# A change to a kernel

A Trainium2 kernel in raw Bass. Each change is traced through the code before it is run; then its result is given, and at the end why.

## The inputs

From the reference program:

~~~python
D_MODEL = 1024
BATCH = 1
SEQ = 512
DEPTH = 2
CHUNK = 64
Q_BLOCK = 128
EPS = 1e-6
MLA_HEADS = 6
MLA_Q_RANK = 256
MLA_KV_RANK = 128
MLA_NOPE = 64
MLA_ROPE = 32
MLA_V = 64
ROPE_THETA = 10000.0
DIFF_HEADS = 6
DIFF_QK = 32
DIFF_V = 2 * DIFF_QK
CH_HEADS = 4
CH_HD = 64
CH_LEFT = 8
CH_BAND = (CH_LEFT + 1) * CHUNK
REL_MAX = 256
N_REL = REL_MAX + CHUNK
MLA_WIDTH = MLA_HEADS * MLA_V
DIFF_WIDTH = DIFF_HEADS * DIFF_V
CH_WIDTH = CH_HEADS * CH_HD
MIX_WIDTH = MLA_WIDTH + DIFF_WIDTH + CH_WIDTH
IN_MLA = MLA_Q_RANK + MLA_KV_RANK + MLA_ROPE
IN_DIFF = 2 * DIFF_HEADS * 2 * DIFF_QK + DIFF_HEADS * DIFF_V
IN_CH = 3 * CH_WIDTH
IN_WIDTH = IN_MLA + IN_DIFF + IN_CH
D_FF = 2816
CONV_W = 3
HEAD_DIM = 64
ROT_DIM = HEAD_DIM // 4
ROPE_THETA_2 = 500000.0
A_Q_HEADS = 8
A_KV_HEADS = 2
A_WINDOW = 128
B_GROUPS = ((128, 1), (512, 4), (2048, 16))
N_B_GROUPS = 3
B_HEADS_PER_GROUP = 4
D_FF_2 = 4 * D_MODEL
PLE_DIM = 256
N_BRANCHES = 2
LN_EPS = 1e-5
B_W = B_HEADS * HEAD_DIM
def setup_inputs(seed=0):
    out = dict(first_inputs(seed))
    for name, value in second_inputs(seed + 1).items():
        if name != "x":
            out[name + "_2"] = value
    return out
def setup_inputs(seed=0):
    import zlib
    import numpy as np
    out = dict(_drawn_inputs(seed))
    spreads = {}
    factors = {'attn_norm': 3.848,
     'mla_q_norm': 8.0,
     'mla_kv_norm': 5.795,
     'diff_norm': 24.944,
     'mla_out_norm': 23.451,
     'chunk_out_norm': 26.044,
     'ffn_norm': 7.211,
     'ffn_conv_b': 6.729,
     'final_norm': 82.061,
     'b_gate_2': 114.825,
     'a_sink_2': 200.0,
     'b_ple_gate_2': 5.865}
    for name, (base, spread) in spreads.items():
        noise = np.random.default_rng([zlib.crc32(name.encode()), seed]).standard_normal(out[name].shape)
        drawn = base * np.exp(spread * noise) if base else spread * noise
        out[name] = __import__('jax').numpy.asarray(drawn.astype(out[name].dtype))
    for name, factor in factors.items():
        out[name] = (out[name] * factor).astype(out[name].dtype)
    return out
~~~

## The kernel

This version passes the check below. Parts that the changes do not touch are left out, as marked.

~~~python
import math
from contextlib import ExitStack
import numpy as np
import concourse.bass as bass
from concourse import mybir
F32 = mybir.dt.float32
F32R = mybir.dt.float32r
I32 = mybir.dt.int32
U8 = mybir.dt.uint8
ALU = mybir.AluOpType
ACT = mybir.ActivationFunctionType
AX = mybir.AxisListType
P = 128
S = 512
NTB = S // P
D = 1024
NC_ = D // P
L = 2
# ... lines 19 to 25 left out
CH_H, CH_HD, CHUNK, REL_MAX = 4, 64, 64, 256
# ... lines 27 to 48 left out
N_ALL = _at
N_COLS = COL["b_gate", 0]
K1 = dict(mask=0, ident=512, halves=640, ones=642, inv=643, sign=644, qs=645)
N_K1 = 648
K2 = dict(wa=0, w0=384, w1=768, w2=896, cos=1024, sin=1536, own=2048, avg=2560, eps=2561, avg0=2563)
# ... lines 54 to 83 left out
        self.base, self.oc, self.qb, self.first, self.last = base, oc, qb, first, last
        self.more = more
def build(nc, xt, weights, cols, k1, k2, relb, pos_row, pos_col, pt, out):
    ctx = ExitStack()
    with ctx:
        sem = lambda n: ctx.enter_context(nc.semaphore(n))
# ... lines 90 to 108 left out
        sq = [place(f"sq{i}", [P, S], F32, take(KB2)) for i in range(4)]
        rx = place("rx", [P, S], F32, take(KB2))
        tmp = [place(f"tmp{i}", [P, S], F32, take(KB2)) for i in range(3)]
# ... lines 112 to 117 left out
        bias = place("bias", [P, CH_H, S], F32, tab_at)
# ... lines 119 to 121 left out
        kc2 = place("kc2", [P, N_K2 + N_ALL - N_COLS], F32, tab_at)
# ... lines 123 to 127 left out
        own = start + size - own_at
# ... lines 129 to 149 left out
        O1f = carve(own_at, own_at + own)
# ... lines 151 to 167 left out
        O2 = carve(own_at, own_at + own)
# ... lines 169 to 176 left out
        O2m = carve(v2_at, own_at + own)
# ... lines 178 to 182 left out
        O2p = carve(own_at, own_at + own)
# ... lines 184 to 186 left out
        pes = [O2p(f"pes{i}", [P, S]) for i in range(NC_)]
        ps = ctx.enter_context(nc.psum_tensor("ps", [P, 8, 512], F32))
# ... lines 189 to 193 left out
        acc, acc_sq, shift_by, mean_of = ps[:, 7, :], ps[:, 5, :], ps[:, 6, :], ps[:, 7, :]
# ... lines 195 to 199 left out
        var = small[:, 80:112].rearrange("p (t w) -> p t w", w=8)
        sdv = small[:, 112:144].rearrange("p (t w) -> p t w", w=8)
        rst = small[:, 144:176].rearrange("p (t w) -> p t w", w=8)
# ... lines 203 to 208 left out
        rstx = small[:, 288:292]
        spare = small[0:1, 300:301]
        ident = kc1[:, K1["ident"]:K1["ident"] + P]
        ones = kc1[:, K1["ones"]:K1["ones"] + 1]
        halves = kc1[:, K1["halves"]:K1["halves"] + 2]
# ... lines 214 to 221 stand in the diff
                return col[:, c:c + 1]
            c += N_K2 - N_COLS
            return kc2[:, c:c + 1]
        w_loaded = [sem(f"w_loaded{i}") for i in range(RING)]
        w_hi_in = [sem(f"w_hi_in{i}") for i in range(RING)]
# ... lines 227 to 231 left out
        x_in = [sem(f"x_in{c}") for c in range(NC_)]
        out_done = sem("out_done")
        par_in = sem("par_in")
        pos_in = sem("pos_in")
        aux_in = sem("aux_in")
# ... lines 237 to 244 stand in the diff
        lo_ready = sem("lo_ready")
        sq_ready = sem("sq_ready")
        sq_used = sem("sq_used")
# ... lines 248 to 254 stand in the diff
        rs_ready = sem("rs_ready")
        rinv_ready = sem("rinv_ready")
        on_ready = sem("on_ready")
        out_squared = sem("out_squared")
        out_summed = sem("out_summed")
# ... lines 260 to 262 left out
        bc_ready = sem("bc_ready")
# ... lines 264 to 298 left out
        def tasks_1(b, l):
# ... lines 300 to 313 left out
            for h, qb in ((2 * i + j, qb) for i in range(CH_H // 2) for qb in range(NTB) for j in range(2)):
# ... lines 315 to 317 left out
                    c_.append(Task([(cq[b][h // 2][r, qb * P:(qb + 1) * P], ck[b][h // 2][r, 0:n])], n, "norm", CH_HD ** -0.5,
                                   [vc[:, kb, h * 64:h * 64 + 64] for kb in range(qb + 1)],
                                   0, None, qb, False, False, add=bias[:, h, S - n:S], after=after,
# ... lines 321 to 442 left out
        def _(pool):
# ... lines 444 to 447 left out
            def low_half(s, i):
                pool.wait_ge(w_loaded[s], i * 16 + 16)
                pool.wait_ge(w_hi_in[s], i * 16 + 16)
                nc.gpsimd.tensor_tensor(wlo[s][:, :], raw[s][:, :], whi[s][:, :].bitcast(F32),
                                        ALU.subtract).then_inc(w_split, 1)
# ... lines 453 to 459 left out
            with pool.Fori(1, N_UNITS // RING) as i:
                load_high(0, i)
                low_half(RING - 1, i - 1)
                for s in range(1, RING):
# ... lines 464 to 469 stand in the diff
            def product(out_ap, w, xx, first, last, need):
                if need is not None:
                    pe.wait_ge(lo_ready, need)
                nc.tensor.matmul(out_ap, w[0], xx[0], start=first, stop=False)
                nc.tensor.matmul(out_ap, w[1], xx[0], start=False, stop=False)
                return nc.tensor.matmul(out_ap, w[0], xx[1], start=False, stop=last)
            def tile(slot, bank, off, step, m, src, kcs, need, wait_unit=None, wait_free=None):
# ... lines 477 to 480 left out
                for n, kc in enumerate(kcs):
# ... lines 482 to 545 left out
            def sums():
                for tb in range(NTB):
                    last = nc.tensor.matmul(ps[:, 4 + tb, 0:1], rx[:, tb * P:(tb + 1) * P], ones, start=True, stop=True)
                last.then_inc(sum_done, 1)
            def first_sums():
                bank = BANK[q.tile]
                pe.wait_ge(sq_used, q.sq)
# ... lines 553 to 556 left out
                last.then_inc(sum_done, 1)
                q.tile += 1
            def first_spread():
                pe.wait_ge(rs_ready, q.norm + 1)
                if USE[q.tile]:
                    pe.wait_ge(d_free[BANK[q.tile]], USE[q.tile])
                spread(BANK[q.tile], wide(0)).then_inc(bc_ready, 1)
                q.tile += 1
                q.norm += 1
            def input_norm():
# ... lines 567 to 569 left out
                pe.wait_ge(sq_used, q.sq)
                sums()
            def input_spread(copied=1):
                pe.wait_ge(rs_ready, q.norm + 1)
                spread(4, wide(0)).then_inc(bc_ready, 1)
# ... lines 575 to 633 left out
                        for tile_n in t.more.get("after", ()):
# ... lines 635 to 728 left out
            for l in range(L):
# ... lines 730 to 764 left out
                def fill(it):
                    bank = BANK[q.tile]
                    if it == AT_STATS:
                        pe.wait_ge(d_free[bank], USE[q.tile])
                        pe.wait_ge(sq_ready, q.sq + 3)
                        for tb in range(NTB):
                            for c in range(3):
                                last = nc.tensor.matmul(ps[:, bank, 2 * tb + c // 2:2 * tb + c // 2 + 1],
                                                        sq[(q.sq + c) % 4][:, tb * P:(tb + 1) * P], ones,
                                                        start=(c != 1), stop=(c != 0))
                        last.then_inc(sq_used, 3)
# ... lines 776 to 783 left out
                    elif it == AT_SPREAD:
                        pe.wait_ge(rs_ready, q.norm + 1)
# ... lines 786 to 788 left out
                        last.then_inc(bc_ready, 1)
                        q.norm += 1
# ... lines 791 to 812 left out
                for i, g in enumerate(FF1_GROUPS):
# ... lines 814 to 822 left out
                    q.chunk += g
                    dense(8, A, g, fneed, g - 2)
            def embed(pneed, js):
                for j in js:
                    tile(q.unit % 4, BANK[q.tile], j * P, 4 * P, P, (phi, plo), (0, 1), pneed, q.unit + 1,
# ... lines 828 to 842 stand in the diff
                if pneed is not None:
                    embed(pneed, [1, 2, 3])
                else:
                    keep_busy(1, kc2[:, K2["cos"]:K2["cos"] + S])
# ... lines 847 to 875 stand in the diff
                dense(5, A, NC_, need)
                values((2, 2, 2, 2), 384, A, need, natural)
                values((2, 2, 2, 2), 512, A, need, by4)
                quarters(FILL[0], A)
                all_read()
# ... lines 881 to 883 left out
                for tb in range(NTB):
# ... lines 885 to 887 left out
                    for r in range(4):
                        last = nc.tensor.matmul(nat[:, tb, :, :].rearrange("p s (g h) -> p s g h", g=2),
                                                kc2[k, K2["own"] + r * P:K2["own"] + (r + 1) * P], md[k, r, :, 1:3, :],
# ... lines 891 to 931 left out
                pneed = q.chunk
                q.chunk += 2
                layer_norm(pneed)
                need = q.chunk
                q.chunk += NC_
                for g in range(FF2_GROUPS):
                    if g == FF2_GROUPS - 1:
                        dense(4, A, NC_)
                        embed(pneed, range(4))
                        dense(4, A, NC_)
                    dense(8, A, NC_, need)
                    fneed = q.chunk
                    q.chunk += 8
                    if g < FF2_GROUPS - 1:
                        dense(8, B, NC_, fneed, NC_ - 2)
                    else:
# ... lines 948 to 954 stand in the diff
            q = Seq()
            V = nc.vector
            step = [0]
            def link(ins):
# ... lines 959 to 961 left out
            def tile_ready(last=True):
# ... lines 963 to 965 left out
                else:
                    dve.wait_ge(part_done, q.part + 1)
                    q.part += 1
# ... lines 969 to 972 left out
            def low(src, dst, i):
                dve.wait_ge(hi_ready, q.chunk + 1)
                V.tensor_tensor(dst[1][:, i, :], src, dst[0][:, i, :].bitcast(F32), ALU.subtract).then_inc(lo_ready, 1)
                q.chunk += 1
            def produce(n, val, dst, at=0, where=None):
                where = where or (lambda i, k: tmp[k % 2][:, :])
# ... lines 979 to 987 left out
            def add_square(c, n=NC_):
                q.sq += 1
                dve.wait_ge(sq_ready, q.sq)
                to, so_far = (rx[:, :] if n < NC_ - 1 or c == n - 1 else acc), (rx[:, :] if n < NC_ - 1 else acc)
                if c == 1:
                    V.tensor_tensor(to, sq[(q.sq - 2) % 4][:, :], sq[(q.sq - 1) % 4][:, :], ALU.add).then_inc(sq_used, 2)
                elif c > 1:
                    dve.wait_ge(sq_used, q.sq - 1)
                    V.tensor_tensor(to, so_far, sq[(q.sq - 1) % 4][:, :], ALU.add).then_inc(sq_used, 1)
            def add_x(c):
                if 0 < c < NC_ - 1:
                    if c > 1:
                        dve.wait_ge(x_summed, q.mu)
                    V.tensor_tensor(rx[:, :] if c == NC_ - 2 else acc, x[:, 0, :] if c == 1 else acc, x[:, c, :],
                                    ALU.add).then_inc(x_summed, 1)
                    q.mu += 1
            def prep_low(c, gain, dst):
                dve.wait_ge(hi_ready, q.chunk + 1)
                V.scalar_tensor_tensor(out=dst[1][:, c, :], in0=x[:, c, :], scalar=gain(c), in1=dst[0][:, c, :].bitcast(F32),
                                       op0=ALU.mult, op1=ALU.subtract).then_inc(lo_ready, 1)
                q.chunk += 1
            def factors(ranges, n_cols, eps, n_chunks, times=None):
                if n_chunks:
                    q.sq += n_chunks
                    dve.wait_ge(sq_used, q.sq)
                else:
                    q.sums += 1
                    dve.wait_ge(sum_done, q.sums)
                for k, (c0, c1, n) in enumerate(ranges):
                    ins = V.tensor_scalar(var[:, :, c0:c1], ps[:, 4:8, c0:c1], 1.0 / n, eps, ALU.mult, ALU.add)
# ... lines 1018 to 1020 left out
                if times is None:
                    V.reciprocal(rst[:, :, 0:n_cols], sdv[:, :, 0:n_cols]).then_inc(rs_ready, 1)
                else:
                    link(V.reciprocal(rst[:, :, 0:n_cols], sdv[:, :, 0:n_cols]))
                    V.tensor_scalar(rst[:, :, times[0]:times[1]], rst[:, :, times[0]:times[1]], times[2], None,
                                    ALU.mult).then_inc(rs_ready, 1)
# ... lines 1027 to 1029 left out
            def attention_1(ts, slots, lam, side):
# ... lines 1031 to 1047 left out
                for it in range(n + 4):
# ... lines 1049 to 1071 left out
                    if 1 <= it <= n:
                        t = ts[it - 1]
                        V.reciprocal(rinv(t.more["ss"]), rsum(t.s0)).then_inc(rinv_ready, 1)
# ... lines 1075 to 1082 left out
            def attention(l, ts, slots, side):
                n = len(ts)
                for it in range(n + 4):
# ... lines 1086 to 1097 left out
                    if 1 <= it <= n and ts[it - 1].kind == "sink":
# ... lines 1099 to 1101 left out
                        V.reciprocal(rinv2(s), rsum(s)).then_inc(ri_ready, 1)
# ... lines 1103 to 1121 left out
            def distances():
# ... lines 1123 to 1127 left out
                for qb in range(NTB):
                    off, n = P * (qb * (qb + 1) // 2), P * (qb + 1)
                    V.tensor_scalar(dist[:, off:off + n], posf[:, 0:n], pci[:, qb:qb + 1], None, ALU.subtract).then_inc(tab_ready, 1)
# ... lines 1131 to 1158 left out
            def rope_96_turn(t):
# ... lines 1160 to 1163 left out
                V.tensor_tensor(tmp[2][R, :], tmp[2][R, :], sin1[R, :], ALU.mult).then_inc(rope_turned, 1)
            def rope_96_add(t):
# ... lines 1166 to 1168 left out
                V.tensor_tensor(t[R, :], t[R, :], tmp[2][R, :], ALU.add).then_inc(rope_done, 1)
# ... lines 1170 to 1176 left out
            for l in range(L):
# ... lines 1178 to 1185 left out
                dve.wait_ge(sum_done, q.sums)
# ... lines 1187 to 1191 left out
                V.reciprocal(rst[:, :, 0:1], sdv[:, :, 0:1]).then_inc(rs_ready, 1)
                q.norm += 1
                dve.wait_ge(rs_ready, q.norm)
                V.tensor_copy(rstx, rst[:, :, 0]).then_inc(tab_ready, 1)
# ... lines 1196 to 1199 left out
                V.reduce_sum(lamt[:, 0:2], tmp[2][:, 0:64].rearrange("p (a d) -> p a d", a=2), axis=AX.X).then_inc(tab_ready, 1)
# ... lines 1201 to 1242 left out
                def side(it):
# ... lines 1244 to 1254 left out
                    if it == AT_STATS + 1:
                        q.sq += 3
                        dve.wait_ge(sq_used, q.sq)
                        sums = ps[:, bank_of("stats"), 0:8].rearrange("p (t w) -> p t w", w=2)
                        V.tensor_scalar(var[:, :, 0:1], sums[:, :, 0:1], 1.0 / 256, EPS, ALU.mult, ALU.add).then_inc(var_ready, 1)
                        V.tensor_scalar(var[:, :, 1:2], sums[:, :, 1:2], 1.0 / 128, EPS, ALU.mult, ALU.add).then_inc(freed("stats"), 1)
# ... lines 1261 to 1263 left out
                    elif it == AT_STATS + 2:
                        q.sd += 1
                        dve.wait_ge(sd_ready, q.sd)
                        V.reciprocal(rst[:, :, 0:2], sdv[:, :, 0:2]).then_inc(rs_ready, 1)
                        q.norm += 1
                    elif it == AT_SPREAD + 1:
                        dve.wait_ge(bc_ready, q.norm)
# ... lines 1271 to 1281 left out
                    if ITEM_AT.get(it - 1, " ")[0] == "Q":
# ... lines 1283 to 1285 left out
                        else:
                            dve.wait_ge(part_done, q.part + list(ITEM_AT).index(it - 1) + 1)
# ... lines 1288 to 1310 left out
                def low_turned(c):
                    dve.wait_ge(hi_ready, q.chunk + 1)
                    V.scalar_tensor_tensor(out=A[1][:, c, :], in0=ps[:, C_BANK[c], :], scalar=gains[c],
                                           in1=A[0][:, c, :].bitcast(F32), op0=ALU.mult, op1=ALU.subtract).then_inc(lo_ready, 1)
# ... lines 1315 to 1326 left out
                q.part += len(ITEM_AT) - 1
# ... lines 1328 to 1334 left out
                V.reciprocal(fac[:, 28:32], fac[:, 28:32]).then_inc(fac_ready, 1)
# ... lines 1336 to 1348 left out
                for g in FF1_GROUPS:
# ... lines 1350 to 1369 left out
                        low(o, A, c)
                    ff += g
                    if ff < FF1_C:
                        residual()
                    elif l + 1 < L:
# ... lines 1375 to 1388 stand in the diff
            A, B = (hi[0], lo[0]), (hi[1], lo[1])
            cos2, sin2 = kc2[:, K2["cos"]:K2["cos"] + S], kc2[:, K2["sin"]:K2["sin"] + S]
            def shifted(c):
                if c == 0:
                    q.ln += 1
                    dve.wait_ge(shift_ready, q.ln)
                V.tensor_tensor(x[:, c, :], x[:, c, :], shift_by, ALU.subtract).then_inc(x_shifted, 1)
                q.x += 1
                if c < NC_ - 1:
# ... lines 1398 to 1401 left out
                    if c == 1:
                        V.tensor_tensor(acc_sq, sq[(q.sq - 2) % 4][:, :], sq[(q.sq - 1) % 4][:, :], ALU.add).then_inc(sq_used, 2)
                    elif c > 1:
                        dve.wait_ge(sq_used, q.sq - 1)
                        V.tensor_tensor(tmp[2][:, :] if c == NC_ - 2 else acc_sq, acc_sq, sq[(q.sq - 1) % 4][:, :],
                                        ALU.add).then_inc(sq_used, 1)
            def layer_norm(l, which, last):
                g_, b_ = f"ln{which}_g", f"ln{which}_b"
                q.sq += 1
                q.mean += 1
                x0 = NC_ * (q.mean - 1)
                def center(c):
# ... lines 1414 to 1429 stand in the diff
                for i in range(NC_ + 1):
                    if i < NC_:
                        if i >= 2:
# ... lines 1433 to 1439 stand in the diff
                    if i and not last:
                        dve.wait_ge(hi_ready, q.chunk + 1)
# ... lines 1442 to 1448 stand in the diff
                    dve.wait_ge(x_back, q.back)
            dve.wait_ge(aux_in, 32 + 16 * L)
            for l in range(L):
                def rope_tile(dst, r):
                    tile_ready()
# ... lines 1454 to 1456 left out
                    link(V.tensor_tensor(tmp[0][:, :], ps[:, bank, :], sin2, ALU.mult))
                    V.tensor_tensor(tmp[2][:, :], ps[:, bank, :], cos2, ALU.mult).then_inc(free(), 1)
                    link(V.stream_shuffle(tmp[1][:, :], tmp[0][:, :], swap8))
                    to, a_, b_ = dst[:, :], tmp[2][:, :], tmp[1][:, :]
# ... lines 1461 to 1464 left out
                def stack_low(src, high, low, r, n_high):
                    dve.wait_ge(stack_hi, n_high)
                    to = (low, low) if low is not None else (high,)
                    for dst, rows in zip(to, (other(r), r)):
                        V.tensor_tensor(dst[rows, :], src[r, :], high[r, :].bitcast(F32), ALU.subtract).then_inc(stack_lo, 1)
# ... lines 1470 to 1475 left out
                for n in range(2):
                    (part,), r, _, need = head_2(l, n)
                    stack_low(*part, r, need)
                q.unit += 8
                def dilated(it):
                    for k, kind in enumerate(FILL_KIND):
# ... lines 1482 to 1488 left out
                    if 2 <= n < A_QH + 12 and it % 4 in (0, 1):
                        parts, r, ropes, need = head_2(l, n)
                        if it % 4 < len(parts):
                            dve.wait_ge(rope_done, ropes)
                            stack_low(*parts[it % 4], r, need - len(parts) + it % 4 if len(parts) > 1 else need)
# ... lines 1494 to 1505 left out
                V.tensor_tensor(by_g(e_w), by_g(ws[:, :, 0, :, :]), low_m.to_broadcast([P, 8, 4, 3]),
                                ALU.subtract).then_inc(wexp_in, 1)
# ... lines 1508 to 1510 left out
                link(V.reciprocal(z_w, sum_w))
# ... lines 1512 to 1520 left out
                for c in range(NC_):
                    dve.wait_ge(lo_ready, q.chunk - 1)
                    o, parts = fv[q.val % 2], (tmp[0][:, :], ps[:, 5, :])
                    for k in range(2):
                        dve.wait_ge(gate_ready, 2 * NC_ * l + 2 * c + k + 1)
                        tile_ready(last=(k == 1))
                        V.tensor_tensor(parts[k], gate_s[2 * c + k][:, :], ps[:, BANK[q.tile], :], ALU.mult).then_inc(free(), 1)
                    for k in (2, 1):
                        dve.wait_ge(d_free[BANK[q.tile - k]], USE[q.tile - k] + 1)
                    V.tensor_tensor(o, parts[0], parts[1], ALU.add).then_inc(val_ready, 1)
                    q.val += 1
                    low(o, B, c)
                dve.wait_ge(aux_in, 32 + 16 * (L + 1) + 16 * l)
# ... lines 1534 to 1547 left out
                def gated_embedding():
                    for r in range(2):
                        if r:
                            q.tile += 4
                            q.unit += 1
                            q.part += 3
                        for j in range(4):
# ... lines 1555 to 1557 left out
                            link(V.tensor_tensor(ps[:, bank, :], ps[:, bank, :], pes[c][:, :], ALU.mult))
# ... lines 1559 to 1580 left out
                layer_norm(l, 2, l == L - 1)
        @block.scalar
        def _(act):
# ... lines 1584 to 1590 left out
            def high(src, dst, i, **kw):
                A_(dst[0][:, i, :], src, ACT.Identity if kw else ACT.Copy, **kw).then_inc(hi_ready, 1)
            def split_high(n, dst, at=0, where=None):
                where = where or (lambda i, k: tmp[k % 2][:, :])
# ... lines 1595 to 1598 left out
            def square(src):
                if q.sq >= 4:
                    act.wait_ge(sq_used, q.sq - 3)
                A_(sq[q.sq % 4][:, :], src, ACT.Square).then_inc(sq_ready, 1)
# ... lines 1603 to 1606 left out
            def prep(gain, dst, ready=True):
                for c in range(NC_):
# ... lines 1609 to 1612 left out
                    A_(dst[0][:, c, :], x[:, c, :], ACT.Copy, scale=gain(c)).then_inc(hi_ready, 1)
                for c in range(NC_):
                    square(x[:, c, :])
            def root(n_cols):
                q.var += 1
                act.wait_ge(var_ready, q.var)
# ... lines 1619 to 1626 stand in the diff
                    q.unit += 1
                else:
                    act.wait_ge(part_done, q.part + 1)
                    q.part += 1
            def free():
# ... lines 1632 to 1634 left out
            def take_values(dst, n_units, n, at, scale=None, rope=False):
                q.unit += n_units
                act.wait_ge(w_used, q.unit)
                for tb in range(NTB):
                    kw = {"scale": rstx[:, tb:tb + 1]} if scale else {}
                    if rope:
                        A_(krn[:, tb, :], ps[:, 4 + tb, n - 64:n + 32], ACT.Copy, **kw)
                    A_(dst[:, tb, at:at + n], ps[:, 4 + tb, 0:n], ACT.Copy, **kw).then_inc(v_free, 1)
            def attention_1(ts, slots, side):
                n = len(ts)
                for it in range(n + 3):
                    if it < n:
                        t, pb = ts[it], slots(it)[0]
                        for m in range(len(t.maps)):
# ... lines 1649 to 1651 left out
                            A_(p_ap, p_ap, ACT.Exp, bias=ngm(s), scale=-1.0, accum_out=rsum(s)).then_inc(exp_done, 1)
                            q.s += 1
                    if 0 <= it - 2 < n:
# ... lines 1655 to 1658 left out
                        A_(slots(i)[1][t.id % 2][:, 0:t.n], ps[:, T_BANK_1, 0:t.n], ACT.Copy).then_inc(pt_ready, 1)
                    side(it)
                q.on += n
            def attention(ts, slots, stacks, side):
                n = len(ts)
                for it in range(n + 3):
                    if it < n:
                        t, s = ts[it], ts[it].s0
                        act.wait_ge(s_free, s + 1)
                        if t.kind == "sink":
                            q.sink += 1
                            act.wait_ge(ngm_ready, q.sink)
                            A_(esk(s), t.more["sink"], ACT.Exp, bias=ngm(s))
                        p_ap = slots(it)[0][it % 4][:, 0:t.n]
                        A_(p_ap, p_ap, ACT.Exp, bias=t.more.get("m", ngm(s)), scale=-1.0,
# ... lines 1674 to 1676 left out
                    if 0 <= it - 2 < n:
# ... lines 1678 to 1681 left out
                        A_(slots(i)[1][t.id % 2][:, 0:t.n], ps[:, TO_BANK[i % 3], 0:t.n], ACT.Copy).then_inc(pt_ready, 1)
# ... lines 1683 to 1685 left out
            act.dma_start(bias[:, 0:2, :], relb[0][:, 0:2, :]).then_inc(aux_in, 16)
            act.dma_start(bias[:, 2:4, :], relb[0][:, 2:4, :]).then_inc(aux_in, 16)
            R = slice(64, 96)
            tabs = 0
            kr = tmp[1]
            for l in range(L):
# ... lines 1692 to 1703 left out
                A_(sdv[:, :, 0:1], var[:, :, 0:1], ACT.Sqrt).then_inc(sd_ready, 1)
                q.tile += 1
                q.norm += 1
                act.wait_ge(bc_ready, q.norm)
                A_(rx[:, :], ps[:, BANK[q.tile], :], ACT.Copy).then_inc(free(), 1)
# ... lines 1709 to 1723 left out
                def high_turned(c):
                    q.chunks += 1
                    act.wait_ge(chunk_turned, q.chunks)
                    A_(A[0][:, c, :], ps[:, C_BANK[c], :], ACT.Copy, scale=gains[c]).then_inc(hi_ready, 1)
                def side(it):
                    if it in SQUARE_AT:
                        k, n_out = SQUARE_AT[it]
                        if k == 0:
                            act.wait_ge(sq_used, q.sq)
# ... lines 1733 to 1735 left out
                        A_(square_of(l).rearrange("p (q c) -> p q c", q=NTB), to_square(l)[k],
                           ACT.Square).then_inc(out_squared, 1)
# ... lines 1738 to 1744 left out
                    elif it == AT_SPREAD + 2:
# ... lines 1746 to 1751 left out
                        q.norm += 1
                    if it - 1 in ITEM_AT:
                        name = ITEM_AT[it - 1]
                        kind, j, bank = name[0], int(name[1]), bank_of(name)
                        if name != LAST_ITEM:
                            q.part += 1
                        if kind in "KV":
                            act.wait_ge(part_done, q.part)
                        if kind == "K":
                            A_(mk[b][2 * j][0:64, :], ps[0:64, bank, :], ACT.Copy)
                            A_(mk[b][2 * j + 1][0:64, :], ps[64:128, bank, :], ACT.Copy).then_inc(freed(name), 1)
                        elif kind == "V":
                            A_(vm[:, j, :], ps[:, bank, 0:384], ACT.Copy).then_inc(freed(name), 1)
                    if it == AT_FACTOR:
                        q.var += 1
                        act.wait_ge(var_ready, q.var)
                        A_(fac[:, 0:28], fac[:, 0:28], ACT.Sqrt).then_inc(sd_ready, 1)
# ... lines 1769 to 1772 left out
                    if it in (AT_KR + 2, AT_KR + 4):
                        if it == AT_KR + 2:
                            act.wait_ge(rope_done, l + 1)
                        for h in ((0, 1), (2, 3, 4, 5))[it == AT_KR + 4]:
                            A_(mk[b][h][64:128, :], kr[64:128, :], ACT.Copy).then_inc(kcopy, 1)
# ... lines 1778 to 1780 left out
                if l + 1 < L:
                    act.dma_start(bias[:, :, :], relb[l + 1]).then_inc(aux_in, 16)
                else:
                    act.dma_start(kc2[:, :], k2).then_inc(aux_in, 16)
                for b_ in (2, 3):
                    act.wait_ge(d_free[b_], q.freed(b_))
                q.var += 1
                act.wait_ge(var_ready, q.var)
                A_(fac[:, 28:32], fac[:, 28:32], ACT.Sqrt).then_inc(sd_ready, 1)
# ... lines 1790 to 1794 left out
                root(1)
                q.norm += 1
                act.wait_ge(bc_ready, q.norm)
                A_(rx[:, :], ps[:, 4, :], ACT.Copy).then_inc(r_ready, 1)
                ff = 0
                for g in FF1_GROUPS:
                    for c in range(g):
                        fc = ff + c
                        for k in range(2):
# ... lines 1804 to 1807 left out
                            A_(cv[k], hb[k][:, 2:S + 2], ACT.Identity, bias=pcol("conv", l, 3 * 44 + j),
# ... lines 1809 to 1815 left out
                    q.unit += 8
            for c in range(NC_):
                if c == NC_ - 1:
                    root_table()
                x_written(c)
# ... lines 1821 to 1827 stand in the diff
            def square_shifted(c):
                q.x += 1
                act.wait_ge(x_shifted, q.x)
                square(x[:, c, :])
            def embedded(j):
                tile_ready(last=(j % 4 == 3))
                A_(pes[j][:, :], ps[:, BANK[q.tile], :], ACT.Copy).then_inc(free(), 1)
            def layer_norm(l, which, last):
# ... lines 1836 to 1845 stand in the diff
                    q.val += 1
                    act.wait_ge(val_ready, q.val)
                    src = tmp[(q.val - 1) % 2][:, :]
                    if not last:
                        high(src, A, c, bias=pcol(b_, l, c))
                    A_(x[:, c, :], src, ACT.Identity, bias=pcol(b_, l, c)).then_inc(o_done if last else x_back, 1)
                    if which == 1 and c in (1, 2, 3):
                        embedded(c)
            for l in range(L):
                q.tile += 5
                q.unit += 5
                act.wait_ge(rope_done, L + 17 * l + 5)
                def stack_high(src, high, low, r):
                    for rows in (r, other(r)) if low is not None else (r,):
                        A_(high[rows, :], src[r, :], ACT.Copy).then_inc(stack_hi, 1)
                for kv in range(A_KVH):
                    stack_high(ak, stack[2 * kv], stack[2 * kv + 1], slice(64 * kv, 64 * kv + 64))
                for n in range(2):
                    (part,), r, _, _ = head_2(l, n)
                    stack_high(*part, r)
                take_values(v2, 4, 384, 0)
                take_values(v2, 4, 512, 384)
                def gate(j):
                    tile_ready()
                    A_(gate_s[j][:, :], ps[:, BANK[q.tile], :], ACT.Identity,
                       bias=pcol("b_gate", l, 8 * (j % 2) + j // 2)).then_inc(free(), 1)
                def gates(it):
                    for k, kind in enumerate(FILL_KIND):
# ... lines 1874 to 1878 left out
                def stacks(it):
                    n = (it + 5) // 4
                    if it % 4 == 3 and n < A_QH + 12:
                        parts, r, ropes, _ = head_2(l, n)
                        act.wait_ge(rope_done, ropes)
                        for src, high, low in parts:
                            A_(high[r, :], src[r, :], ACT.Copy).then_inc(stack_hi, 1)
                    elif it % 4 == 0 and A_QH <= it // 4 + 1 < A_QH + 12:
                        parts, r, _, _ = head_2(l, it // 4 + 1)
                        src, high, _ = parts[1]
                        A_(high[other(r), :], src[r, :], ACT.Copy).then_inc(stack_hi, 1)
# ... lines 1890 to 1907 left out
                for c in range(NC_):
# ... lines 1909 to 1913 left out
                    q.part += 1
                    split_high(1, B, c, where=lambda i, k: fv[k % 2])
                act.dma_start(praw[:, :, :], pt[l]).then_inc(aux_in, 16)
                act.wait_ge(aux_in, 32 + 16 * (L + 1) + 16 * l)
# ... lines 1918 to 1925 left out
                for g in range(FF2_GROUPS):
                    if g == FF2_GROUPS - 1:
                        for r in range(2):
# ... lines 1929 to 1931 left out
                            for j in range(4):
                                bank = ps[:, BANK[q.tile], :]
                                tile_ready()
                                A_(bank, bank, ACT.Sigmoid, bias=pcol("b_ple", l, 4 * r + j)).then_inc(sig_ready, 1)
# ... lines 1936 to 2097 left out
~~~

## The check

Each version is built for the chip and then run in the instruction-level simulator with its race detector on. The run must end, and the outputs must be finite and agree with the reference within bounds. A version can fail by a data race, a semaphore race, a deadlock, NaN or inf, wrong values, a read of memory that it has not written, or a refusal by the build. The simulator fills memory that was never written with NaN and refuses most reads of bytes that still belong to an earlier tile. The race detector takes semaphore waits and drains, with what follows from them, as order. Queue order serves between TensorE's matmuls and transposes, except in the row-tile case below; on another engine it does not order a compute instruction's write after an earlier compute instruction's read, whatever the distance. It also counts as data races, when nothing orders them, two engines on one PSUM bank and 32-partition quadrant, reads included; two matmuls from different row tiles of one tiling mode into one bank and quadrant; and two Pool instructions in which different Q7 cores both read or both write the same 16 partitions, the cores being counted from each operand's start partition. A wait on an engine's compute instruction covers its earlier compute instructions. Most reads of SBUF or PSUM bytes last written under another tensor's name are refused, padding included.

## Change 1, to the kernel above

~~~diff
--- before.py
+++ after.py
@@ -214,8 +214,10 @@
         one_avg = kc2[:, K2["avg"]:K2["avg"] + 1]
         avg = one_avg.to_broadcast([P, P])
         avg_first = kc2[:, K2["avg0"]:K2["avg0"] + 1].to_broadcast([P, P])
-        eps_of = lambda k: kc2[0:1, K2["eps"] + k:K2["eps"] + k + 1]
-        root_row = tmp[2][0:1, :]
+        eps_of = lambda k: kc2[:, K2["eps"] + k:K2["eps"] + k + 1]
+        mean_col, msq_col = ps[:, 5, 0:NTB], ps[:, 4, 0:NTB]
+        mean_sq, var_col, sd_col = var[:, :, 1], var[:, :, 0], sdv[:, :, 0]
+        mean_copy, LAST_OWN = pes[0], 4
         def pcol(name, layer, j):
             c = COL[name, layer] + j
             if c < N_COLS:
@@ -237,8 +239,12 @@
         shift_ready = sem("shift_ready")
         x_shifted = sem("x_shifted")
         x_centered = sem("x_centered")
-        row_squared = sem("row_squared")
-        row_var = sem("row_var")
+        mean_col_made = sem("mean_col_made")
+        mean_squared = sem("mean_squared")
+        mean_copied = sem("mean_copied")
+        var_made = sem("var_made")
+        mean_again = sem("mean_again")
+        last_centered = sem("last_centered")
         sig_ready = sem("sig_ready")
         val_ready = sem("val_ready")
         hi_ready = sem("hi_ready")
@@ -248,7 +254,7 @@
         sum_done = sem("sum_done")
         x_summed = sem("x_summed")
         mean_ready = sem("mean_ready")
-        row_rooted = sem("row_rooted")
+        sd_made = sem("sd_made")
         x_back = sem("x_back")
         var_ready = sem("var_ready")
         sd_ready = sem("sd_ready")
@@ -464,6 +470,9 @@
                     load_high(s, i)
                     low_half(s - 1, i)
             low_half(RING - 1, N_UNITS // RING - 1)
+            pool.wait_ge(mean_copied, 1)
+            for c in range(LAST_OWN, NC_):
+                nc.gpsimd.tensor_tensor(x[:, c, :], x[:, c, :], mean_copy[:, :], ALU.subtract).then_inc(last_centered, 1)
         @block.tensor
         def _(pe):
             q = Seq()
@@ -828,15 +837,15 @@
                          USE[q.tile]).then_inc(w_used if j == 3 else part_done, 1)
                     q.tile += 1
                 q.unit += 1 if 3 in js else 0
-            def factor_from_row(pneed=None):
+            def column_mean(out_col, parts):
+                for tb in range(NTB):
+                    for k, part in enumerate(parts):
+                        last = nc.tensor.matmul(out_col[:, tb:tb + 1], part[:, tb * P:(tb + 1) * P], one_avg,
+                                                start=k == 0, stop=k == len(parts) - 1)
+                return last
+            def spread_factor(pneed=None):
                 if pneed is not None:
                     embed(pneed, [0])
-                q.root += 1
-                pe.wait_ge(row_rooted, q.root)
-                for tb in range(NTB):
-                    last = nc.tensor.matmul(ps[:, 5, tb:tb + 1], root_row[:, tb * P:(tb + 1) * P], ones[0:1, :],
-                                            start=True, stop=True)
-                last.then_inc(sum_done, 1)
                 pe.wait_ge(rs_ready, q.norm + 1)
                 spread(4, wide(0)).then_inc(bc_ready, 1)
                 q.norm += 1
@@ -847,29 +856,31 @@
             pe.wait_ge(r_ready, q.bca)
             pe.wait_ge(aux_in, 32 + 16 * L)
             pe.wait_ge(sq_used, q.sq + NC_ - 1)
-            nc.tensor.matmul(ps[0:1, 4, :], one_avg, rx[:, :], start=True, stop=False)
             q.sq += NC_
             pe.wait_ge(sq_ready, q.sq)
-            nc.tensor.matmul(ps[0:1, 4, :], one_avg, sq[(q.sq - 1) % 4][:, :], start=False, stop=True).then_inc(sq_used, 1)
-            factor_from_row()
+            column_mean(msq_col, (rx[:, :], sq[(q.sq - 1) % 4][:, :])).then_inc(sq_used, 1)
+            spread_factor()
             A, B = (hi[0], lo[0]), (hi[1], lo[1])
             M = (ohi, olo)
             def first_mean(t):
                 pe.wait_ge(d_free[BANK[t]], USE[t] + 1)
                 nc.tensor.matmul(shift_by, avg_first, x[:, 0, :], start=True, stop=True).then_inc(shift_ready, 1)
-            def layer_norm(pneed=None):
+            def layer_norm(pneed=None, last=False):
                 q.mu += NC_ - 2
                 pe.wait_ge(x_summed, q.mu)
                 nc.tensor.matmul(mean_of, avg, rx[:, :], start=True, stop=False)
                 q.sq += NC_
                 pe.wait_ge(sq_used, q.sq - 1)
-                nc.tensor.matmul(ps[0:1, 4, :], one_avg, tmp[2][:, :], start=True, stop=False)
                 q.x += NC_
                 pe.wait_ge(x_shifted, q.x)
                 nc.tensor.matmul(mean_of, avg, x[:, NC_ - 1, :], start=False, stop=True).then_inc(mean_ready, 1)
+                column_mean(mean_col, (rx[:, :], x[:, NC_ - 1, :])).then_inc(mean_col_made, 1)
                 pe.wait_ge(sq_ready, q.sq)
-                nc.tensor.matmul(ps[0:1, 4, :], one_avg, sq[(q.sq - 1) % 4][:, :], start=False, stop=True).then_inc(sq_used, 1)
-                factor_from_row(pneed)
+                column_mean(msq_col, (tmp[2][:, :], sq[(q.sq - 1) % 4][:, :])).then_inc(sq_used, 1)
+                if last:
+                    nc.tensor.matmul(shift_by, avg, rx[:, :], start=True, stop=False)
+                    nc.tensor.matmul(shift_by, avg, x[:, NC_ - 1, :], start=False, stop=True).then_inc(mean_again, 1)
+                spread_factor(pneed)
             for l in range(L):
                 need = q.chunk
                 q.chunk += NC_
@@ -948,7 +959,7 @@
                         dense(3, B, NC_, fneed, NC_ - 2)
                         first_mean(q.tile - 3)
                         dense(5, B, NC_)
-                layer_norm()
+                layer_norm(last=l == L - 1)
             assert q.unit == N_UNITS, (q.unit, N_UNITS)
         @block.vector
         def _(dve):
@@ -1375,14 +1386,12 @@
                         residual(lambda c: prep_low(c, lambda c: pcol("attn_norm", 1, c), B))
                     else:
                         residual(lambda c: add_square(c, NC_ - 1) if c < NC_ - 1 else None)
-            def factor_from_row():
-                q.sums += 1
-                dve.wait_ge(sum_done, q.sums)
-                V.reciprocal(rst[:, :, 0], ps[:, 5, 0:4]).then_inc(rs_ready, 1)
-                q.norm += 1
-                dve.wait_ge(bc_ready, q.norm)
             q.sq += 1
-            factor_from_row()
+            q.root += 1
+            dve.wait_ge(sd_made, q.root)
+            V.reciprocal(rst[:, :, 0], sd_col).then_inc(rs_ready, 1)
+            q.norm += 1
+            dve.wait_ge(bc_ready, q.norm)
             produce(NC_, lambda c, o: V.scalar_tensor_tensor(out=o, in0=x[:, c, :], scalar=pcol("final", 0, c), in1=ps[:, 4, :],
                                                              op0=ALU.mult, op1=ALU.mult),
                     (hi[0], lo[0]), where=lambda i, k: x[:, i, :])
@@ -1414,16 +1423,19 @@
                     if c == NC_ - 1:
                         dve.wait_ge(sq_ready, q.sq)
                     V.tensor_tensor(x[:, c, :], x[:, c, :], mean_of, ALU.subtract).then_inc(x_centered, 1)
-                dve.wait_ge(row_squared, q.mean)
-                dve.wait_ge(sq_used, q.sq)
-                V.tensor_tensor(rx[0:1, :], ps[0:1, 4, :], rx[0:1, :], ALU.subtract).then_inc(row_var, 1)
+                own = LAST_OWN if last else NC_
+                dve.wait_ge(mean_ready, q.mean)
                 for c in (0, 1):
                     center(c)
-                q.sums += 1
-                dve.wait_ge(sum_done, q.sums)
-                V.reciprocal(rst[:, :, 0], ps[:, 5, 0:4]).then_inc(rs_ready, 1)
+                dve.wait_ge(mean_squared, q.mean)
+                dve.wait_ge(sq_used, q.sq)
+                V.tensor_tensor(var_col, msq_col, mean_sq, ALU.subtract).then_inc(var_made, 1)
+                center(2)
+                q.root += 1
+                dve.wait_ge(sd_made, q.root)
+                V.reciprocal(rst[:, :, 0], sd_col).then_inc(rs_ready, 1)
                 q.norm += 1
-                for c in (2, 3, 4):
+                for c in (3,) if last else (3, 4):
                     center(c)
                 dve.wait_ge(bc_ready, q.norm)
                 v0 = q.val
@@ -1433,7 +1445,10 @@
                             dve.wait_ge(*((o_done, i - 1) if last else (lo_ready, q.chunk)))
                             if not last:
                                 dve.wait_ge(x_back, q.back + i - 1)
-                        dve.wait_ge(x_centered, x0 + i + 1)
+                        if i < own:
+                            dve.wait_ge(x_centered, x0 + i + 1)
+                        else:
+                            dve.wait_ge(last_centered, i - own + 1)
                         V.scalar_tensor_tensor(out=tmp[(v0 + i) % 2][:, :], in0=x[:, i, :], scalar=pcol(g_, l, i),
                                                in1=ps[:, 4, :], op0=ALU.mult, op1=ALU.mult).then_inc(val_ready, 1)
                         q.val += 1
@@ -1442,7 +1457,7 @@
                         V.scalar_tensor_tensor(out=A[1][:, i - 1, :], in0=tmp[(v0 + i - 1) % 2][:, :], scalar=pcol(b_, l, i - 1),
                                                in1=A[0][:, i - 1, :].bitcast(F32), op0=ALU.add, op1=ALU.subtract).then_inc(lo_ready, 1)
                         q.chunk += 1
-                    if i in (0, 3, 4):
+                    if i in (0, 3, 4) and not last:
                         center({0: 5, 3: 6, 4: 7}[i])
                 if not last:
                     q.back += NC_
@@ -1619,8 +1634,8 @@
                 A_(sdv[:, :, 0:n_cols], var[:, :, 0:n_cols], ACT.Sqrt).then_inc(sd_ready, 1)
             def root_table():
                 A_(spare, ident[0:1, 0:1], ACT.Sqrt)
-            def row_root(k, row):
-                A_(root_row, row, ACT.Sqrt, bias=eps_of(k)).then_inc(row_rooted, 1)
+            def column_root(k, mean_square):
+                A_(sd_col, mean_square, ACT.Sqrt, bias=eps_of(k)).then_inc(sd_made, 1)
             def tile_ready(last=True):
                 if last:
                     act.wait_ge(w_used, q.unit + 1)
@@ -1821,7 +1836,7 @@
                 square(x[:, c, :])
             act.wait_ge(aux_in, 32 + 16 * L)
             act.wait_ge(sq_used, q.sq)
-            row_root(0, ps[0:1, 4, :])
+            column_root(0, msq_col)
             q.norm += 1
             split_high(NC_, (hi[0], lo[0]), where=lambda i, k: x[:, i, :])
             A, B = (hi[0], lo[0]), (hi[1], lo[1])
@@ -1836,10 +1851,13 @@
                 b_ = f"ln{which}_b"
                 q.mean += 1
                 square_shifted(NC_ - 1)
-                act.wait_ge(mean_ready, q.mean)
-                A_(rx[0:1, :], ps[0:1, 7, :], ACT.Square).then_inc(row_squared, 1)
-                act.wait_ge(row_var, q.mean)
-                row_root(1, rx[0:1, :])
+                act.wait_ge(mean_col_made, q.mean)
+                A_(mean_sq, mean_col, ACT.Square).then_inc(mean_squared, 1)
+                act.wait_ge(var_made, q.mean)
+                column_root(1, var_col)
+                if last:
+                    act.wait_ge(mean_again, 1)
+                    A_(mean_copy[:, :], shift_by, ACT.Copy).then_inc(mean_copied, 1)
                 if which == 1:
                     embedded(0)
                 for c in range(NC_):
~~~

### Trace

1. Hunks in order.
- Names: `eps_of` widens from one partition to 128. `root_row` goes. `mean_col` is bank 5 columns 0:4 and `msq_col` is bank 4 columns 0:4. `mean_sq`, `var_col` and `sd_col` are columns of `var` and `sdv`. `mean_copy` is `pes[0]`, and `LAST_OWN` is 4.
- Semaphores: `row_squared`, `row_var` and `row_rooted` are replaced by seven new ones.
- Pool: after its loop, four subtracts on x[4..7].
- PE: `column_mean` is new, and `spread_factor` loses its row transposition and `sum_done`. The first norm and `layer_norm` are rewritten, and a repeat of the mean goes into bank 6 for the last norm.
- DVE: waits on `sd_made`, forms the variance as columns, and centers only 0..3 in the last norm.
- Act: `column_root`, the square of `mean_col`, and the copy of bank 6 into `pes[0]`.

2. Are the column matmuls legal and correct? `part[:, tb*P:(tb+1)*P]` is [128,128] stationary, `one_avg` is [128,1] moving, and the output is [128,1]; all are F32. Output m is the sum over partitions of part[k, tb*128+m]/1024. For tb=0, k=0 starts and k=1 adds. For tb=1, k=0 starts again and clears the bits of bank 5 or 4. The Trainium skill (PSUM page) says that clears bits, not data, and column 0 is already complete, so its sum survives. The groups never interleave.

3. Does the open `mean_of` group in bank 7 suffer? It starts on `rx` and ends on `x[:, NC_ - 1, :]` before any column matmul, and those write banks 5 and 4.

4. Bank 5 before `mean_col`: DVE accumulates `acc_sq` there for c=1..5 and reads it last at c=6, writing `tmp[2]`. The increments are 2 at c=1 and 1 each at c=2..6, 7 in all. PE has passed `pe.wait_ge(sq_used, q.sq - 1)`, which is the seventh. Nothing of DVE remains in bank 5. Act then reads it behind `mean_col_made`.

5. Bank 4 now takes writes in four quadrants instead of one. Earlier readers are full-height evacuations that lie before DVE's last square add or shift. The same waits cover all quadrants. DVE reads `msq_col` after `dve.wait_ge(sq_used, q.sq)`, the eighth increment, which sits on the last column matmul. The spread into bank 4 waits for `rs_ready`, after that read. In the first norm Act reads `msq_col`, then `sd_made`, the reciprocal and `rs_ready` follow in a chain.

6. Could `embed(pneed, [0])` use bank 4 or 5 while these are live? BANK is left out. In the passing code that tile would have met DVE's read of bank 4, and a tile in bank 5 would have been open to the row transposition before Act's `embedded(0)`. The new code puts live columns in the same two banks. No printed line gives a conflict.

7. Early centers: DVE writes x0 and x1 after only `mean_ready`. Readers of x0 are DVE's own adds, Act's square and `first_mean`. PE passed `x_summed`, `x_shifted` and the seventh `sq_used` before the increment of `mean_ready`, so all of these are covered. Of the chunks of x, the PE `column_mean` reads x7 only. In the norms that are not last, x7 is centered at i=4, after `bc_ready`, which follows those matmuls.

8. Bank 7 during the centers: Act no longer squares `ps[0:1, 7, :]`, so DVE is its only reader. `rx` is no longer overwritten, so PE's later reads of it see the full sum of x0..x6. `tmp[2]` also stays intact, since the root row is gone and values use `tmp[0]` and `tmp[1]`.

9. Small columns. Act writes `mean_sq` (`var[:, :, 1]`), and DVE reads it after `mean_squared`. DVE writes `var_col`, Act reads it after `var_made` and writes `sd_col`, and DVE reads that after `sd_made`. In the next norm Act's write of `mean_sq` follows DVE's old read through the shifts and PE. The subtract has one PSUM input and one SBUF input, both [128,4], which is legal.

10. Counts. `sd_made` gets 1 from the first norm and 1 from each of four layer norms. DVE's `q.root` goes 1, then 2..5. `mean_col_made`, `mean_squared` and `var_made` run 1..4 against `q.mean`. `sum_done` loses PE's increment and DVE's `q.sums += 1` together. `q.root` on DVE comes from the same `Seq` class that PE used.

11. Deadlock in the last norm? Act squares x7. PE gives `mean_ready`, `mean_col_made`, `sq_used`, then `mean_again`, and waits for `rs_ready`. Act squares the mean, waits for `var_made`, roots, then waits for `mean_again`, which PE issued without needing Act's root. DVE centers 0,1, forms the variance, centers 2, takes the reciprocal, then centers 3. No cycle appears.

12. Bank 6: the repeated mean is written after `x_shifted` for all eight chunks, so DVE's reads of `shift_by` are done. It starts a new group with the same operands, and Act reads it after `mean_again`. `l == L - 1` on PE matches `last` of the which=2 norm on DVE.

13. `pes[0]`: does DVE still need it? `gated_embedding` reads it before the shifts, and Act's copy follows `mean_again`, hence `x_shifted`. The name is the one Act wrote before, and Pool reads it under that name after `mean_copied`.

14. Pool subtracts: all operands are SBUF, F32, [128,512], start partition 0, so every core keeps its own partitions. x4..x7: DVE's shifts and adds are covered through PE. Act's squares precede its copy. PE's reads of x7, including the repeat, precede `mean_again`. Pool's weight loop needs only unit releases by then.

15. DVE loop, last norm: x0 = 24. i=0 waits `x_centered` 25, i=3 waits 28, and exactly four centers give 28. i=4 waits `last_centered` 1, i=7 waits 4. The extra centers at i=0,3,4 are suppressed. Act overwrites x[c] only after `val_ready`, after DVE read it.

16. `eps_of` now reads partitions 1..127 of the eps columns. The DMA `act.dma_start(kc2[:, :], k2)` writes the whole tensor, so nothing is unwritten. The host fill is left out; zeros there would only drop a tiny epsilon, unless a variance is near it. The semaphore total also cannot be formed, and it grows by four.

17. Weighing: no fault was found. The riskiest new access is Pool's in-place write of x7 against PE's mean reads and Act's square, closed by `pool.wait_ge(mean_copied, 1)` behind `act.wait_ge(mean_again, 1)`. What stays open is the unseen fill of eps and the unseen bank map. The forecast is a pass.

Verdict before the run: it passes the check (chance of passing: 85 in 100).

### Result

The version passed the check. It also gave the right result on a Trainium2 chip.

## Why change 1 passed

A near version failed with a data race:

~~~text
PsumBankConflict: PSUM bank conflict (core 0): Activation READ(ps) and the earlier DVE READ(ps) both use PSUM bank 7, partitions 0-31, and nothing orders them: the earlier instruction is DVE instruction #2917 and engine Activation is only synchronized with DVE instructions through #2915.
Prior Instruction I-21487 : DVE TensorTensor out=[dt.float32@x_49_set+512:[[4096, 128], [1, 512]]] in=[dt.float32@x_49_set+512:[[4096, 128], [1, 512]], dt.float32@ps_set+3584:[[4096, 128], [1, 512]]] op=AluOpType.subtract  update:S[x_centered]++1
[cut]
~~~

From that version to this one (the hunks that bear on the fault; 2 others are left out):

~~~diff
--- before.py
+++ after.py
@@ -868,5 +866,5 @@
                 pe.wait_ge(d_free[BANK[t]], USE[t] + 1)
                 nc.tensor.matmul(shift_by, avg_first, x[:, 0, :], start=True, stop=True).then_inc(shift_ready, 1)
-            def layer_norm(pneed=None):
+            def layer_norm(pneed=None, last=False):
                 q.mu += NC_ - 2
                 pe.wait_ge(x_summed, q.mu)
@@ -880,4 +878,7 @@
                 pe.wait_ge(sq_ready, q.sq)
                 column_mean(msq_col, (tmp[2][:, :], sq[(q.sq - 1) % 4][:, :])).then_inc(sq_used, 1)
+                if last:
+                    nc.tensor.matmul(shift_by, avg, rx[:, :], start=True, stop=False)
+                    nc.tensor.matmul(shift_by, avg, x[:, NC_ - 1, :], start=False, stop=True).then_inc(mean_again, 1)
                 spread_factor(pneed)
             for l in range(L):
@@ -959,5 +960,5 @@
                         first_mean(q.tile - 3)
                         dense(5, B, NC_)
-                layer_norm()
+                layer_norm(last=l == L - 1)
             assert q.unit == N_UNITS, (q.unit, N_UNITS)
         @block.vector
@@ -1851,11 +1852,11 @@
                 q.mean += 1
                 square_shifted(NC_ - 1)
-                if last:
-                    act.wait_ge(mean_ready, q.mean)
-                    A_(mean_copy[:, :], mean_of, ACT.Copy).then_inc(mean_copied, 1)
                 act.wait_ge(mean_col_made, q.mean)
                 A_(mean_sq, mean_col, ACT.Square).then_inc(mean_squared, 1)
                 act.wait_ge(var_made, q.mean)
                 column_root(1, var_col)
+                if last:
+                    act.wait_ge(mean_again, 1)
+                    A_(mean_copy[:, :], shift_by, ACT.Copy).then_inc(mean_copied, 1)
                 if which == 1:
                     embedded(0)
~~~

The easiest place to break is the last norm, where Act must copy the full mean for Pool while DVE subtracts the same mean from x0 to x3. In the near version both took it from bank 7: `A_(mean_copy[:, :], mean_of, ACT.Copy)` waited only for `mean_ready`, and so did DVE's `center(0)` and `center(1)`. The message names this pair: Activation READ(ps) and DVE instruction #2917 on bank 7, a subtract with `ps_set+3584` (7 × 512) that increments `x_centered`. Its offset `x_49_set+512` is chunk 1, so it is `center(1)`.

The deciding rule is that two engines on one PSUM bank and quadrant must be ordered, reads included. The check, the message and the Trainium skill's PSUM page all state it.

This version repeats the mean with `nc.tensor.matmul(shift_by, avg, x[:, NC_ - 1, :], start=False, stop=True).then_inc(mean_again, 1)` into bank 6, and Act copies `shift_by` after `act.wait_ge(mean_again, 1)`. DVE's last bank 6 reads are the shifts, which PE waited for through `x_shifted`. Act's square of the mean reads bank 5 columns, so DVE alone reads bank 7. Pool starts only at `mean_copied`, behind PE's reads of x7 and Act's squares.

The trace in hindsight. The forecast was right. Steps 8 and 12 decided it: DVE is bank 7's only reader, and Act's copy reads bank 6 behind `mean_again`. Step 17 ranked Pool's write of x7 as riskiest; the near run points instead to the source bank of the copy, which those two steps had closed. The recount agrees: seven `sq_used` increments before the eighth, five of `sd_made`, `x_centered` 25 to 28, and `last_centered` 1 to 4. Steps 6, 13, 14 and 16 rested partly on left-out lines: the bank map, part of `gated_embedding`, the body of `load_high` in Pool's loop, the eps fill and the semaphore total. The pass settles these for the simulator, and the chip's right result supports the values.

To carry over. When a change lets a second engine copy a PSUM result that another engine is already reading, check that the two reads of that bank are ordered or use different banks; a shared wait on the producing matmul orders neither read against the other.
